# A change to a kernel

A Trainium2 kernel in raw Bass. Each change is traced through the code before it is run; then its result is given, and at the end why.

## The inputs

From the reference program:

~~~python
D_MODEL = 1024
BATCH = 1
SEQ = 256
DEPTH = 2
GDN_HEADS = 8
GDN_DK = 128
GDN_DV = 128
GDN_QK = GDN_HEADS * GDN_DK
GDN_WIDTH = GDN_HEADS * GDN_DV
GDN_CONV_CH = 2 * GDN_QK + GDN_WIDTH
CONV_WIDTH = 5
CHUNK = 64
DIFF_HEADS = 8
DIFF_DH = 64
DIFF_DV = 2 * DIFF_DH
DIFF_QK = DIFF_HEADS * 2 * DIFF_DH
DIFF_WIDTH = DIFF_HEADS * DIFF_DV
Q_BLOCK = 128
ROPE_THETA = 500000.0
ROPE_DIM = DIFF_DH // 4
EPS = 1e-6
_SEG = (GDN_QK, GDN_QK, GDN_WIDTH, 4 * GDN_HEADS, GDN_WIDTH,
        DIFF_QK, DIFF_QK, DIFF_WIDTH, DIFF_WIDTH, D_MODEL, D_MODEL)
N_IN = sum(_SEG)
SPLIT_IDX = tuple(sum(_SEG[:i + 1]) for i in range(len(_SEG) - 1))
DEPTH_2 = 1
MIX_WIDTH = D_MODEL
POOL_WIDTH = MIX_WIDTH // 2
POOL_WINDOWS = (2, 4, 8, 16)
N_POOL_GROUPS = len(POOL_WINDOWS)
POOL_GROUP_DIM = POOL_WIDTH // N_POOL_GROUPS
ATTN_WIDTH = MIX_WIDTH - POOL_WIDTH
HEAD_DIM = 64
N_ATTN_HEADS = ATTN_WIDTH // HEAD_DIM
DILATED_BRANCHES = ((128, 1), (512, 4), (2048, 16))
ATTN_BLOCK = 128
def setup_inputs(seed=0):
    out = dict(first_inputs(seed))
    for name, value in second_inputs(seed + 1).items():
        if name != "x":
            out[name + "_2"] = value
    return out
def setup_inputs(seed=0):
    import zlib
    import numpy as np
    out = dict(_drawn_inputs(seed))
    spreads = {}
    factors = {'diff_subln_w': 3.834,
     'b_router_2': 2.678,
     'b_gate_up_2': 8.0,
     'b_down_2': 8.0,
     'g_ple_2': 7.592}
    for name, (base, spread) in spreads.items():
        noise = np.random.default_rng([zlib.crc32(name.encode()), seed]).standard_normal(out[name].shape)
        drawn = base * np.exp(spread * noise) if base else spread * noise
        out[name] = __import__('jax').numpy.asarray(drawn.astype(out[name].dtype))
    for name, factor in factors.items():
        out[name] = (out[name] * factor).astype(out[name].dtype)
    return out
~~~

## The kernel

This version passes the check below. Parts that the changes do not touch are left out, as marked.

~~~python
import math
from contextlib import ExitStack
import numpy as np
import concourse.bass as bass
from concourse import mybir
F32 = mybir.dt.float32
I32 = mybir.dt.int32
ALU = mybir.AluOpType
ACT = mybir.ActivationFunctionType
AXX = mybir.AxisListType.X
P = 128
S = 256
NT = S // P
D = 1024
KC = D // P
DEPTH = 2
H = 8
PAIRS = 4
NB = 512
CH = 3 * D
CB = CH // P
TAPS = 5
PAD = TAPS // 2
AB = 3 * D
# ... lines 25 to 28 left out
BASE = 16
# ... lines 30 to 38 left out
ROPE_HALF = 8
NEG = -1e30
DIFF_SCALE = 64 ** -0.5
C_ID, C_TRI, C_STRICT, C_IOTA, C_LVL = 0, 128, 384, 512, 640
# ... lines 43 to 45 left out
C_MISC = C_ID16 + BASE
C_N = C_MISC + 12
V_NORM, V_MIX, V_FFN, V_PLE, V_FIN, V_POOL, V_N = 0, 16, 24, 32, 40, 48, 52
# ... lines 49 to 52 left out
def shape_constants():
# ... lines 54 to 94 left out
    return {"c_main": c, "c_band": band.reshape(S, 4 * S), "c_count": count.astype(np.float32), "c_bucket": oh}
def block_kernel(nc, a, out):
    ctx = ExitStack()
    with ctx:
        def sb(name, shape, dt=F32):
            return ctx.enter_context(nc.sbuf_tensor(name, shape, dt))
        sems = {}
        def s(name):
            if name not in sems:
# ... lines 104 to 112 stand in the diff
        def await_once(eng, signal):
            for name, signals in ONCE.items():
                if signal in signals:
                    eng.wait_ge(s(name), signals.index(signal) + 1)
# ... lines 117 to 121 left out
            def do(self, ins):
                self.n += 1
                ins.then_inc(self.sem, 1)
            def fence(self, but=0):
                self.eng.wait_ge(self.sem, self.base + self.n - but)
            def link(self, ins):
                self.do(ins)
                self.fence()
# ... lines 130 to 142 left out
        hT = sb("hT", [P, KC, S])
        c_main = sb("c_main_sb", [P, C_N])
        ident = c_main[:, C_ID:C_ID + P]
# ... lines 146 to 156 left out
        vec = sb("vec", [P, V_N])
        conv_wT = sb("conv_wT", [P, DEPTH * TAPS * CB])
# ... lines 159 to 163 left out
        lam_s, neg_lam = small[:, 28:32], small[:, 32:34]
        st_d, rs_d = small[:, 34:36], small[:, 36:38]
        cosb = sb("cosb", [P, NT, ROPE_HALF])
        sinb = sb("sinb", [P, NT, ROPE_HALF])
        wab = sb("wab", [P, DEPTH * KC * 4 * H])
        ab = sb("ab", [P, 4, NT, H])
        ab_t = sb("ab_t", [P, 3, 2, NT, H])
# ... lines 171 to 173 left out
        ea = sb("ea", [P, 2, H])
        R_GDN, R_SUB, R_ALOG, R_DT, R_LAM, R_N = 0, 128, 256, 272, 288, 544
        rows = sb("rows", [P, DEPTH * R_N])
        rounds_i = sb("rounds_i", [P, 1], I32)
        rel = sb("rel", [33, H])
        pos_i = sb("pos_i", [P, NT], I32)
        scratch = nc.dram_tensor("bias_scratch", (H, P, NB), F32).ap()
# ... lines 181 to 194 left out
        def wk(n, k=1):
            return view(W0 + int(n * NB), int(k * NB))
# ... lines 197 to 218 left out
            return bass.AP(one.tensor, one.offset, dims)
        Lc, Uc = (wk(10 + n).rearrange("p (d k c) -> p d k c", d=2, c=BASE) for n in range(2))
        Bc = [wk(n).rearrange("p (d k c) -> p d k c", d=2, c=BASE) for n in (12, 20)]
        tc = wk(21).rearrange("p (d k c) -> p d k c", d=2, c=BASE)
# ... lines 223 to 228 stand in the diff
        T_f, V_f = wk(2), wk(3)
        T, V = units(T_f), units(V_f)
        Lv = [units(wk(4 + q)) for q in range(TOP)]
        vbeta, kk2, us, wSt, qsoh = (units(wk(n)) for n in (7, 8, 9, 14, 15))
# ... lines 233 to 235 left out
        qkTh = wk(16)
# ... lines 237 to 268 left out
        gatesT = view(8672, 256)
# ... lines 270 to 280 left out
        pb = [ctx.enter_context(nc.psum_tensor(f"bank{n}", [P, NB], F32)) for n in range(8)]
        block = ctx.enter_context(nc.Block())
        LAYER_TILES, seen = [], [0] * SLOTS
        for pos in range(26):
# ... lines 285 to 305 left out
        def tile_read(l, pos):
# ... lines 307 to 310 left out
            if pos < 16:
                return "z_ps", l * 8 + 2 * (pos - 11)
            if pos < 24:
                return "merge_ps1", l * 8 + pos - 15
            return "xo_ps", l * 4 + pos - 21
        lay = "(k p) n -> p k n"
        @block.sync
        def _(sp):
# ... lines 319 to 336 stand in the diff
                    sp.wait_ge(s(read[slot][0]), read[slot][1])
                load(dst, src, f"w_in_slot{slot}")
                read[slot] = reader
            for l in range(DEPTH):
                for pos in range(26):
# ... lines 342 to 351 stand in the diff
                        sp.wait_ge(s("rows_stored"), 16 * (l + 1))
                        for rows_of, dst, name in ((0, E_all, "g_rows_in"), (4 * H, LT_all, "b_rows_in")):
                            load(dst.rearrange("p h u c -> p (h u c)"),
                                 rows_scratch[rows_of:rows_of + 4 * H, :].rearrange("(o r) c -> o (r c)", o=1).broadcast_to([P, 4 * H * P]), name)
                    if l == 0 and pos == 6:
                        sp.wait_ge(s("bias_rows"), H)
                        for h0, h1 in ((0, 5), (5, H)):
                            load(scratch[h0:h1].rearrange("h p n -> p h n"),
# ... lines 360 to 369 left out
            sp.wait_ge(s("x_added"), 4 * DEPTH)
# ... lines 371 to 375 left out
            for t in range(NT):
                src = bass.AP(scratch.tensor, 255 - t * P, [[NB - 1, P], [P * NB, H], [1, S]])
# ... lines 378 to 381 left out
            def expert(e, i, slots=range(6)):
                for j in slots:
                    if i is None and j in read:
                        sp.wait_ge(s(read[j][0]), read[j][1])
                    if j < 4:
                        src = gate_up_src[ds(e * D + j * 256, 256), :].rearrange("(p k) n -> p (k n)", k=2)
                    else:
                        src = down_src[ds(e * D + (j - 4) * 512, 512), :].rearrange("(p k) n -> p (k n)", k=4)
# ... lines 390 to 398 left out
            await_once(sp, "pooled")
# ... lines 400 to 424 left out
        def _(pe):
            def w_wait(l, pos):
# ... lines 427 to 429 left out
            def transpose16(src, n, ready=None, bank=0):
                for t in range(NT):
                    if ready:
                        pe.wait_ge(s(ready[0]), ready[1] + t * ready[2])
                    for kp in range(4):
                        for kk in range(2):
                            last = pe.transpose(pb[bank + kp][:, (2 * kk + t) * P:(2 * kk + t + 1) * P], src(t, 2 * kp + kk), ident)
                        if t == NT - 1:
                            last.then_inc(s("tr_ps"), 1)
                pe.wait_ge(s("tr_act"), 2 * (n + 1))
                pe.wait_ge(s("tr_dve"), 2 * (n + 1))
            def product(dst, lhs, w, n_k=KC):
                for k in range(n_k):
                    mm = pe.matmul(dst, lhs(k), w(k), start=(k == 0), stop=(k == n_k - 1))
                return mm
# ... lines 445 to 466 stand in the diff
                    if u >= 4:
                        pe.wait_ge(s("qkv_sb"), l * 12 + u - 3)
                    for b in range(2):
                        c = (2 * (u % 2) + b) * P
# ... lines 471 to 496 stand in the diff
                def norm_sums(i):
                    pe.wait_ge(s("qk_sq"), l * 8 + i + 1)
                    if i >= 2:
# ... lines 500 to 675 left out
                for g in range(2):
# ... lines 677 to 681 left out
                    for kind in range(2):
                        w = w_wait(l, 18 + 4 * g + kind)
                        src = (yaT, ybT)[kind]
# ... lines 685 to 690 left out
                for u in range(4):
                    t, g = divmod(u, 2)
                    w = w_wait(l, 24 + g)
                    product(pb[u][:, :], lambda k: mT[:, k, t * P:(t + 1) * P], lambda k: w[:, k, :]).then_inc(s("xo_ps"), 1)
# ... lines 695 to 752 left out
            def pooling():
# ... lines 754 to 759 left out
                mm.then_inc(once("pool_ps"), 1)
            def pool_mixing():
                await_once(pe, "pooled")
# ... lines 763 to 765 left out
                mm.then_inc(once("pmix_ps"), 1)
            def mix_out(u, parts):
                t, g = divmod(u, 2)
                slot = MIX_SLOTS[4 + g]
                if parts[0] == 0:
                    await_once(pe, "pmixed")
# ... lines 772 to 825 left out
            mm.then_inc(once("logits_ps"), 1)
            await_once(pe, "mask_sb")
# ... lines 828 to 831 left out
            pe.matmul(pb[1][:, 2 * NE:3 * NE], ones[:, :], msk[:, 1, :], start=False, stop=True).then_inc(once("rank_ps"), 1)
            await_once(pe, "gates_sb")
            for t in range(NT):
                mm = pe.transpose(pb[2][0:NE, t * P:(t + 1) * P], gates[:, t, :], ident)
            mm.then_inc(once("gatesT_ps"), 1)
            await_once(pe, "gatesT")
# ... lines 838 to 912 left out
            mm.then_inc(once("pT_ps"), 1)
            await_once(pe, "pT_sb")
# ... lines 915 to 917 left out
            for t in range(NT):
                for g in range(2):
                    if t == 0:
                        pe.wait_ge(s(f"w_in_slot{g}"), 16 * (LOADED[g] + 1 + n_items))
                    product(pb[2 * g + t][:, :], lambda k: hT[:, k, t * P:(t + 1) * P], lambda k: slot_w(g)[:, k, :]).then_inc(s("ple_ps"), 1)
# ... lines 923 to 925 left out
        def _(act):
# ... lines 927 to 930 left out
            def copies16(n, scale, bank=0):
                for j, kp in enumerate((0, 2)):
                    act.wait_ge(s("tr_ps"), 4 * n + kp + 1)
                    for kk in range(2):
                        k = 2 * kp + kk
                        dst, sc = scale(k)
                        last = act.activation(dst, pb[bank + kp][:, kk * S:(kk + 1) * S], ACT.Copy, scale=sc)
                    last.then_inc(s("tr_act"), 1)
# ... lines 939 to 945 left out
            def ss_rstd(steps):
                steps.link(act.activation(rstd, ss, ACT.Ln, bias=eps, scale=1.0 / D))
                act.activation(rstd, rstd, ACT.Exp, scale=-0.5).then_inc(s("rstd"), 1)
            def hT_with(at):
                return lambda k: (hT[:, k, :], vec[:, at(k)])
            for l in range(DEPTH):
# ... lines 952 to 964 stand in the diff
            for t in range(NT):
                act.wait_ge(s("x_in"), 16 * (t + 1))
                square_sum(t)
            await_once(act, "ones_set")
            for l in range(DEPTH):
                hb = l * H
# ... lines 971 to 996 stand in the diff
                        act.wait_ge(s("silu_sb"), l * 12 + u - 1)
                    act.activation(sgm[u % 2], conv_o[u % 2], ACT.Sigmoid).then_inc(s("sgm_sb"), 1)
                def unit_squares(i):
# ... lines 1000 to 1003 left out
                def unit_rnorms(i):
# ... lines 1005 to 1009 left out
                    act.activation(qk_rn[i % 2], qk_rn[i % 2], ACT.Exp, scale=-0.5).then_inc(s("qk_rn"), 1)
                def decay_exp(n):
                    for u in range(4):
                        c = n + u * H
                        last = act.activation(E_all[:, n, u, :], E_all[:, n, u, :], ACT.Relu, bias=gcum[:, c:c + 1], scale=-1.0)
                    last.then_inc(s("gd_diff"), 1)
                    act.wait_ge(s("gd_diff"), hb + n + 1)
                    act.activation(E_all[:, n], E_all[:, n], ACT.Exp, scale=-1.0).then_inc(s("gd_ex"), 1)
                for u in range(12):
                    if l == 0 and u in (7, 8):
# ... lines 1020 to 1025 stand in the diff
                unit_squares(1)
                sigmoid_unit(11)
                act.preload_act_table_set("natural_log_exp_and_others")
                act.wait_ge(s("gcum_cp"), l + 1)
                act.activation(eg[:, :], gcum[:, :], ACT.Exp)
                act.activation(gend[:, :], gend[:, :], ACT.Exp).then_inc(s("gcum_sb"), 1)
# ... lines 1032 to 1046 left out
                def level_copy(n, q):
                    act.wait_ge(s("gd_v_ps"), (hb + n) * TOP + q + 1)
                    act.activation(V, units(pb[V_BANK[q]][:, :]), ACT.Copy).then_inc(s("gd_vcopy"), 1)
                def uw_copies(n):
                    act.wait_ge(s("gd_uw_ps"), hb + n + 1)
                    act.activation(wT, units(pb[7][:, 0:2 * P]), ACT.Copy).then_inc(s("gd_uw_sb"), 1)
                    act.activation(us, units(pb[2][:, :]), ACT.Copy).then_inc(s("gd_uw_sb"), 1)
                def state_copy(n):
                    act.wait_ge(s("gd_s_ps"), hb + n + 1)
                    act.activation(St, units(pb[7][:, 2 * P:4 * P]), ACT.Copy).then_inc(s("gd_s_sb"), 1)
                def query_state(n):
                    act.wait_ge(s("gd_ws_ps"), hb + n + 1)
                    for d in range(2):
                        c = n + (1 + d) * H
                        last = act.activation(qs[:, d, :], pb[2][:, (2 + d) * P:(3 + d) * P], ACT.Copy, scale=eg[:, c:c + 1])
                    last.then_inc(s("gd_qs"), 1)
                def chunk_rstd(n):
# ... lines 1064 to 1068 left out
                    act.activation(rs_o, rs_o, ACT.Exp, scale=-0.5).then_inc(s("gd_rs"), 1)
                def attention_squares(n):
                    act.wait_ge(s("at_o_ps"), hb + n + 1)
                    for t in range(NT):
                        last = act.activation(pm[:, 0, t, 0:P], pb[5][:, t * P:(t + 1) * P], ACT.Square, accum_out=st_d[:, t:t + 1])
                    last.then_inc(s("at_ss"), 1)
                def attention_rstd(n):
                    act.wait_ge(s("at_ss"), hb + n + 1)
                    in_head.link(act.activation(rs_d, st_d, ACT.Ln, bias=eps, scale=1.0 / P))
                    act.activation(rs_d, rs_d, ACT.Exp, scale=-0.5).then_inc(s("at_rs"), 1)
                def attention_qkT(n):
                    act.wait_ge(s("at_qkT_ps"), hb + n + 1)
                    act.activation(qkTh, pb[4][:, :], ACT.Copy).then_inc(s("at_qkT"), 1)
                def attention_exps(n):
                    act.wait_ge(s("at_max"), hb + n + 1)
                    for m in range(2):
                        for t in range(NT):
                            i = 2 * m + t
                            last = act.activation(pm[:, m, t, :], pb[5 + m][:, t * S:(t + 1) * S], ACT.Exp,
                                                  bias=nmx[:, i:i + 1], scale=DIFF_SCALE, accum_out=ssum[:, i:i + 1])
                    last.then_inc(s("at_exp"), 1)
# ... lines 1090 to 1095 left out
                def z_last():
                    in_head.fence()
                    act.activation(mz, mz, ACT.Exp, scale=-1.0).then_inc(s("z_exp"), 1)
                for n in range(H):
# ... lines 1100 to 1120 left out
                    act.activation(aT, units(pb[4][:, :]), ACT.Copy).then_inc(s("at_pT"), 1)
# ... lines 1122 to 1130 left out
                def gate_exps(g, t):
# ... lines 1132 to 1138 left out
                    for m in range(2):
                        last = act.activation(mg[2 * t + m], mg[2 * t + m], ACT.Exp, scale=-1.0)
                    last.then_inc(s("merge_exp"), 1)
# ... lines 1142 to 1148 left out
                for t in range(NT):
                    act.wait_ge(s("x_added"), 4 * l + 2 * (t + 1))
                    square_sum(t)
            me.start(0)
            await_once(act, "mix_gain")
# ... lines 1154 to 1162 left out
            for t in range(NT):
                act.activation(r12[:, t:t + 1], rstd2[:, t:t + 1], ACT.Copy, scale=rstd[:, t:t + 1]).then_inc(s("r12"), 1)
            act.wait_ge(s("r12"), NT)
            def z2_copy(i):
                act.wait_ge(s("z2_ps"), i + 1)
                act.activation(z2[:, (i // 2 + 1) % 4, 0, :], pb[i % 4][:, :], ACT.Copy, scale=r12[:, 0:1]).then_inc(s("z2_sb_act"), 1)
            def pair_qk(i):
# ... lines 1170 to 1172 left out
                act.activation(qkT2, pb[4][:, :], ACT.Copy).then_inc(s("at_qkT"), 1)
            def pair_exps(i):
                act.wait_ge(s("at_max"), DEPTH * H + i + 1)
                for j in range(4):
                    p_j = p2[i % 2][:, j * S:(j + 1) * S]
                    last = act.activation(p_j, p_j, ACT.Exp, bias=nmx[:, j:j + 1])
                last.then_inc(s("at_exp"), 1)
            def pair_aT(i):
# ... lines 1181 to 1183 left out
                for m in range(2):
                    last = act.activation(aT2[:, 4 * m:4 * m + 4, :], units(pb[(7, 0)[m]][:, :]), ACT.Copy)
                last.then_inc(s("at_pT"), 1)
            def pair_oT(i):
                act.wait_ge(s("at_qkT_ps"), DEPTH * H + PAIRS + i + 1)
                act.activation(mixT[:, 4 + i, :], pb[4][:, 0:S], ACT.Copy).then_inc(s("at_qkT"), 1)
# ... lines 1190 to 1198 left out
            await_once(act, "pool_ps")
            act.activation(pooledT[:, 0:NB], pb[2][:, :], ACT.Copy)
            act.activation(pooledT[:, NB:2 * NB], pb[3][:, :], ACT.Copy).then_inc(once("pooled"), 1)
            await_once(act, "pmix_ps")
            for g in range(4):
                last = act.activation(mixT[:, g, :], pb[2 + g // 2][:, (g % 2) * S:(g % 2 + 1) * S], ACT.Copy,
                                      scale=vec[:, V_POOL + g:V_POOL + g + 1])
            last.then_inc(once("pmixed"), 1)
# ... lines 1207 to 1218 left out
            await_once(act, "top_neg")
            for t in range(NT):
                last = act.activation(gates[:, t, :], logits[:, t, :], ACT.Exp, bias=rt[:, t:t + 1])
            last.then_inc(once("gate_exp"), 1)
            await_once(act, "gatesT_ps")
            act.activation(gatesT[0:NE, :], pb[2][0:NE, 0:2 * P], ACT.Copy).then_inc(once("gatesT"), 1)
            def gathered(n):
                act.wait_ge(s("gather_ps"), n)
                act.activation(Xs, pb[3][:, :], ACT.Copy).then_inc(s("X_sb"), 1)
            def turned(n):
                act.wait_ge(s("XT_ps"), n)
                act.activation(XT, pb[3][:, :].rearrange("p (c h t) -> p c h t", c=4, h=2), ACT.Copy).then_inc(s("XT_sb"), 1)
# ... lines 1231 to 1236 left out
            with act.Fori(0, n_items) as i:
# ... lines 1238 to 1242 left out
                act.activation(ysb, pb[2][:, :], ACT.Copy).then_inc(s("y_sb"), 1)
            act.preload_act_table_set("natural_log_exp_and_others")
            await_once(act, "pT_ps")
            act.activation(pT, pb[3][:, :].rearrange("p (k t) -> p k t", k=2), ACT.Copy).then_inc(once("pT_sb"), 1)
            copies16(10, lambda k: (hT[:, k, :], vec[:, V_PLE + k:V_PLE + k + 1]))
            row_rstd(me, xn3, "x_moe")
            def last_rstd(t):
# ... lines 1250 to 1252 left out
                act.activation(rstd[:, t:t + 1], rstd[:, t:t + 1], ACT.Exp, scale=-0.5).then_inc(s("rstd"), 1)
            for u in range(4):
# ... lines 1255 to 1257 left out
                act.activation(pl[u], pl[u], ACT.Exp, scale=-1.0).then_inc(s("ple_exp"), 1)
# ... lines 1259 to 1262 left out
        def _(dve):
# ... lines 1264 to 1269 left out
            def copies16(n, scale, bank=0):
                for kp in (1, 3):
                    dve.wait_ge(s("tr_ps"), 4 * n + kp + 1)
                    for kk in range(2):
                        dst, sc = scale(2 * kp + kk)
                        src = pb[bank + kp][:, kk * S:(kk + 1) * S]
                        last = dve.tensor_copy(dst, src) if sc is None else dve.tensor_scalar(dst, src, sc, None, ALU.mult)
                    last.then_inc(s("tr_dve"), 1)
            def normed(dst, n, row, signal):
                dve.wait_ge(s("rstd"), n)
                for t in range(NT):
                    dve.scalar_tensor_tensor(dst[:, t, :], x[:, t, :], rstd[:, t:t + 1], row, ALU.mult, ALU.mult).then_inc(s(signal), 1)
            me.do(dve.memset(small[:, :], EPS))
            me.do(dve.memset(ones[:, :], 1.0))
            me.do(dve.memset(rel[32:33, :], 1.0))
            me.fence()
            me.link(dve.memset(one1, 1.0))
# ... lines 1287 to 1293 stand in the diff
                me.link(dve.tensor_tensor(ang, cosb[:, :, 0:1].broadcast_to([P, NT, ROPE_HALF]),
                                          inv_freq.unsqueeze(1).broadcast_to([P, NT, ROPE_HALF]), ALU.mult))
                MAGIC = 1.5 * 2.0 ** 23
                TWO_PI = (6.28125, 0.00193500518798828125, 2 * math.pi - 6.28125 - 0.00193500518798828125)
                for dst, quarter in ((sinb, 0.0), (cosb, 0.25)):
                    me.link(dve.tensor_scalar(turn, ang, 1.0 / (2 * math.pi), quarter, ALU.mult, ALU.add))
                    me.link(dve.tensor_scalar(turn, turn, MAGIC, None, ALU.add))
                    me.link(dve.tensor_scalar(turn, turn, MAGIC, None, ALU.subtract))
                    me.link(dve.scalar_tensor_tensor(dst[:, :, :], turn, -TWO_PI[0], ang, ALU.mult, ALU.add))
                    me.link(dve.scalar_tensor_tensor(dst[:, :, :], turn, -TWO_PI[1], dst[:, :, :], ALU.mult, ALU.add))
                    me.link(dve.scalar_tensor_tensor(dst[:, :, :], turn, -TWO_PI[2], dst[:, :, :], ALU.mult, ALU.add))
                    if quarter:
                        me.link(dve.tensor_scalar(dst[:, :, :], dst[:, :, :], math.pi / 2, None, ALU.add))
# ... lines 1307 to 1313 stand in the diff
                    me.link(dve.tensor_tensor(lam_p[:, 0:128].rearrange("p (a c) -> p a c", a=2), lp[:, :, 0, :], lp[:, :, 1, :], ALU.mult))
                    me.link(dve.tensor_reduce(lam_s[:, 2 * l:2 * l + 2], lam_p[:, 0:128].rearrange("p (a c) -> p a c", a=2), AXX, ALU.add))
                    sub = rows[:, l * R_N + R_SUB:l * R_N + R_SUB + P]
                    me.link(dve.tensor_scalar(sub, sub, one_lam[:, l:l + 1], None, ALU.mult))
                dve.tensor_scalar(lam_s, lam_s, 1.0, None, ALU.mult).then_inc(once("lam_sums"), 1)
            def lambda_ends():
                await_once(dve, "lam_exp")
                lam2 = lam_s.rearrange("p (l a) -> p l a", a=2)
# ... lines 1322 to 1325 left out
            for l in range(DEPTH):
                hb = l * H
                copies16(4 * l, lambda k: (hT[:, k, :], vec[:, l * KC + V_NORM + k:l * KC + V_NORM + k + 1]), 4)
                dve.wait_ge(s("rstd"), l + 1)
                for t in range(NT):
# ... lines 1331 to 1356 stand in the diff
                                      rr.unsqueeze(1).broadcast_to([P, 2, S]), ALU.mult).then_inc(s("qkv_sb"), 1)
                def conv_unit(u):
                    dve.wait_ge(s("qkv_sb"), l * 12 + u + 1)
                    if u >= 2:
                        dve.wait_ge(s("silu_sb"), l * 12 + u - 1)
                    for j in range(TAPS):
                        for m in range(2):
                            b = 2 * u + m
                            src, dst = conv_b[:, b, j:j + S], conv_o[u % 2][:, m * S:(m + 1) * S]
# ... lines 1366 to 1371 left out
                            ins = dve.scalar_tensor_tensor(dst, src, w, dst, ALU.mult, ALU.add)
                            if j == TAPS - 1 and m == 1:
# ... lines 1374 to 1376 left out
                def silu_unit(u):
                    dve.wait_ge(s("sgm_sb"), l * 12 + u + 1)
                    dve.tensor_tensor(qkv_unit(u), conv_o[u % 2].rearrange("p (b c) -> p b c", b=2),
# ... lines 1380 to 1388 stand in the diff
                        silu_unit(u - 1)
                    if u == 2:
                        dve.wait_ge(s("gcum_ps"), l + 1)
                        in_layer.link(dve.tensor_copy(gcum[:, :], pb[5][:, 0:32]))
                        dve.tensor_tensor(gend[:, :], pb[5][:, 32:64], gcum[:, :], ALU.subtract).then_inc(s("gcum_cp"), 1)
                        in_layer.do(dve.tensor_copy(gp[:, 0:32].rearrange("p (h u) -> p u h", u=4), gcum.rearrange("p (u h) -> p u h", u=4)))
                        dve.tensor_copy(gp[:, 32:64].rearrange("p (h u) -> p u h", u=4),
                                        ab[:, 0:2].rearrange("p d t h -> p (d t) h")).then_inc(s("gp_sb"), 1)
# ... lines 1397 to 1402 stand in the diff
                    x1, x2 = v4[:, :, :, 0:ROPE_HALF], v4[:, :, :, ROPE_HALF:2 * ROPE_HALF]
                    for t in range(NT):
                        cs = cosb[:, t:t + 1, :].broadcast_to([P, 16, ROPE_HALF])
                        sn = sinb[:, t:t + 1, :].broadcast_to([P, 16, ROPE_HALF])
# ... lines 1407 to 1423 left out
                def gram_decay(n):
# ... lines 1425 to 1430 left out
                    dve.tensor_tensor(E4, E4, kk4[:, 1:2].broadcast_to([P, 2, NT, P]), ALU.mult).then_inc(s("gd_kkd"), 1)
# ... lines 1432 to 1438 left out
                def invert_base(n0, n1):
                    a, b = 2 * n0, 2 * n1
                    in_layer.link(dve.tensor_copy(Uc[:, :, a:b, :], id16.unsqueeze(1).unsqueeze(1).broadcast_to([P, 2, b - a, BASE])))
                    def row_copies(i):
                        w = BASE - 1 - i
                        for d in range(2):
                            row, lo = (i, i + 1) if d == 0 else (BASE - 1 - i, 0)
# ... lines 1446 to 1505 left out
                def beta_kv(n):
                    kv = units(pb[4][:, :])
                    dve.wait_ge(s("gd_kv_ps"), hb + n + 1)
                    dve.tensor_tensor(vbeta.rearrange("p (d t) c -> p d t c", d=2),
                                      kv.rearrange("p (s t) c -> p s t c", s=2)[:, 1:2].broadcast_to([P, 2, NT, P]),
                                      ab[:, 0:2, :, n:n + 1].broadcast_to([P, 2, NT, P]), ALU.mult).then_inc(s("gd_vb"), 1)
# ... lines 1512 to 1627 left out
                def gate_merge(g, t):
# ... lines 1629 to 1633 left out
                    dve.tensor_tensor(qb[:, t, g * NB:(g + 1) * NB], mg[2 * t], mg[2 * t + 1], ALU.add).then_inc(s("merged"), 1)
# ... lines 1635 to 1648 left out
                    dve.tensor_tensor(xs, xs, pb[u][:, :], ALU.add).then_inc(s("x_added"), 1)
# ... lines 1650 to 1719 left out
            dve.tensor_scalar(rt[:, 0:2].unsqueeze(2), top8[:, :, 0:1], -1.0, None, ALU.mult).then_inc(once("top_neg"), 1)
# ... lines 1721 to 1726 left out
            src, dst = m_eq, pre0
            for sh in (1, 2, 4, 8, 16):
                r2.do(dve.tensor_copy(dst[:, :, 0:sh], src[:, :, 0:sh]))
                r2.link(dve.tensor_tensor(dst[:, :, sh:NE], src[:, :, sh:NE], src[:, :, 0:NE - sh], ALU.add))
                src, dst = dst, (pre1 if dst is pre0 else pre0)
# ... lines 1732 to 1734 left out
            dve.tensor_tensor(msk, msk, m_gt, ALU.add).then_inc(once("mask_sb"), 1)
# ... lines 1736 to 1852 left out
~~~

## The check

Each version is built for the chip and then run in the instruction-level simulator with its race detector on. The run must end, and the outputs must be finite and agree with the reference within bounds. A version can fail by a data race, a semaphore race, a deadlock, NaN or inf, wrong values, a read of memory that it has not written, or a refusal by the build. The simulator fills memory that was never written with NaN and refuses most reads of bytes that still belong to an earlier tile. The race detector takes semaphore waits and drains, with what follows from them, as order. Queue order serves between TensorE's matmuls and transposes, except in the row-tile case below; on another engine it does not order a compute instruction's write after an earlier compute instruction's read, whatever the distance. It also counts as data races, when nothing orders them, two engines on one PSUM bank and 32-partition quadrant, reads included; two matmuls from different row tiles of one tiling mode into one bank and quadrant; and two Pool instructions in which different Q7 cores both read or both write the same 16 partitions, the cores being counted from each operand's start partition. A wait on an engine's compute instruction covers its earlier compute instructions. Most reads of SBUF or PSUM bytes last written under another tensor's name are refused, padding included.

## Change 1, to the kernel above

~~~diff
--- before.py
+++ after.py
@@ -104,9 +104,9 @@
                 sems[name] = ctx.enter_context(nc.semaphore(name))
             return sems[name]
         ONCE = {
-            "pe_once": ("vec_ps", "pool_ps", "pmix_ps", "logits_ps", "rank_ps", "gatesT_ps", "pT_ps"),
-            "act_once": ("vec_sb", "lam_exp", "sincos", "pooled", "pmixed", "gate_exp", "gatesT", "pT_sb"),
-            "dve_once": ("ones_set", "mix_gain", "lam_sums", "angles", "top_neg", "mask_sb", "gates_sb"),
+            "pe_once": ("vec_ps", "taps_ps", "gain_ps", "pool_ps", "pmix_ps", "logits_ps", "rank_ps", "gatesT_ps", "pT_ps"),
+            "act_once": ("vec_sb", "taps_sb", "lam_exp", "sincos", "gain_sb", "pooled", "pmixed", "gate_exp", "gatesT", "pT_sb"),
+            "dve_once": ("ones_set", "lam_sums", "angles", "mix_gain", "top_neg", "mask_sb", "gates_sb"),
         }
         def once(signal):
             return next(s(name) for name, signals in ONCE.items() if signal in signals)
@@ -223,6 +223,7 @@
         gp, gpT = wk(15)[:, 0:64], wk(15)[0:64, 64:64 + P]
         rr_in, rr = wk(16, 0.5).rearrange("p (t c) -> p t c", t=NT), wk(16.5, 0.5)
         bucket = wk(13)[0:33, :]
+        gains = wk(8)[0:V_N - V_MIX, 0:P]
         bias_at = [17, 18, 19, 20, 21, 10, 11, 12]
         Us_f = [wk(n) for n in range(2)]
         Us = [units(f) for f in Us_f]
@@ -319,18 +320,16 @@
             def load(dst, src, name, **kw):
                 sp.dma_start(dst, src, **kw).then_inc(s(name), 16)
             load(c_main[:, C_ID:C_TRI], a["c_main"][:, C_ID:C_TRI], "vec_in")
+            load(wk(0)[V_NORM:V_MIX, 0:P], a["norm_w"].rearrange("l (k p) -> (l k) p", p=P), "vec_in")
             for t in range(NT):
                 load(x[:, t, :], a["x"][0, t * P:(t + 1) * P, :], "x_in")
-            load(wk(0)[V_NORM:V_MIX, 0:P], a["norm_w"].rearrange("l (k p) -> (l k) p", p=P), "vec_in")
-            for row, name in ((V_MIX, "g_mix_2"), (V_FFN, "g_ffn_2"), (V_PLE, "g_ple_2"), (V_FIN, "final_norm_w")):
-                src = a[name] if name != "final_norm_w" else a[name].rearrange("(l n) -> l n", l=1)
-                load(wk(0)[row:row + 8, 0:P], src.rearrange("l (k p) -> (l k) p", p=P), "vec_in")
-            load(wk(0)[V_POOL:V_N, 0:P], a["pool_scale_2"].rearrange("l (k p) -> (l k) p", p=P), "vec_in")
             for l in range(DEPTH):
-                load(wk(0)[0:TAPS * CB, (1 + l) * P:(2 + l) * P], a["conv_w"][l].rearrange("w (b p) -> (w b) p", p=P), "vec_in")
-            for l in range(DEPTH):
-                load(wab[:, l * 256:(l + 1) * 256].rearrange("p (k n) -> p k n", k=KC),
-                     a["w_in"][l, :, AB:AB + 4 * H].rearrange(lay, p=P), "wab_in")
+                load(wk(0)[0:TAPS * CB, (1 + l) * P:(2 + l) * P], a["conv_w"][l].rearrange("w (b p) -> (w b) p", p=P), "x_in")
+            def gain_rows():
+              for row, name in ((V_MIX, "g_mix_2"), (V_FFN, "g_ffn_2"), (V_PLE, "g_ple_2"), (V_FIN, "final_norm_w")):
+                  src = a[name] if name != "final_norm_w" else a[name].rearrange("(l n) -> l n", l=1)
+                  load(gains[row - V_MIX:row - V_MIX + 8, :], src.rearrange("l (k p) -> (l k) p", p=P), "vec_in")
+              load(gains[V_POOL - V_MIX:V_N - V_MIX, :], a["pool_scale_2"].rearrange("l (k p) -> (l k) p", p=P), "vec_in")
             read = {}
             def load_tile(dst, src, slot, reader):
                 if slot in read:
@@ -342,10 +341,14 @@
                     slot = LAYER_TILES[pos][0]
                     load_tile(slot_w(slot), tile_src(l, pos).rearrange(lay, p=P), slot, tile_read(l, pos))
                     if l == 0 and pos == 0:
-                        load(c_main[:, C_TRI:C_N], a["c_main"][:, C_TRI:C_N], "const_in")
-                        load(pos_i[:, :], a["positions"][0].rearrange("(t p) -> p t", p=P), "const_in", allow_slow_non_contiguous=True)
+                        for n in range(DEPTH):
+                            load(wab[:, n * 256:(n + 1) * 256].rearrange("p (k n) -> p k n", k=KC),
+                                 a["w_in"][n, :, AB:AB + 4 * H].rearrange(lay, p=P), "wab_in")
+                    if l == 0 and pos == 1:
+                        load(c_main[:, C_TRI:C_MISC], a["c_main"][:, C_TRI:C_MISC], "const_in")
                         load(rel[0:32, :], a["rel_bias_2"], "const_in")
                         load(bucket, a["c_bucket"], "const_in")
+                        gain_rows()
                     if pos == 5:
                         sp.wait_ge(s("gpT_sb"), l + 1)
                         load(rows_scratch, gpT, "rows_stored")
@@ -445,22 +448,25 @@
             def blk(ap):
                 return lambda t, k: ap[:, t, k * P:(k + 1) * P]
             await_once(pe, "ones_set")
-            pe.wait_ge(s("vec_in"), 16 * (7 + DEPTH))
-            pe.transpose(pb[0][:, 0:V_N], wk(0)[0:V_N, 0:P], ident[0:V_N, 0:V_N])
+            pe.wait_ge(s("vec_in"), 16 * 2)
+            pe.transpose(pb[0][:, 0:V_MIX], wk(0)[0:V_MIX, 0:P], ident[0:V_MIX, 0:V_MIX]).then_inc(once("vec_ps"), 1)
+            pe.wait_ge(s("x_in"), 16 * (NT + DEPTH))
             for l in range(DEPTH):
                 last = pe.transpose(pb[1][:, l * P:l * P + TAPS * CB], wk(0)[0:TAPS * CB, (1 + l) * P:(2 + l) * P],
                                     ident[0:TAPS * CB, 0:TAPS * CB])
-            last.then_inc(once("vec_ps"), 1)
+            last.then_inc(once("taps_ps"), 1)
             for l in range(DEPTH):
                 hb = l * H
-                transpose16(blk(x), 4 * l, ("x_added", 4 * l - 2, 2) if l > 0 else ("x_in", 16, 16), 4)
+                transpose16(blk(x), 4 * l, ("x_added", 4 * l - 2, 2) if l > 0 else None, 4)
+                def ab_product():
+                    for t in range(NT):
+                        mm = product(pb[6][:, t * 32:(t + 1) * 32], lambda k: hT[:, k, t * P:(t + 1) * P],
+                                     lambda k: wab[:, l * 256 + k * 32:l * 256 + (k + 1) * 32])
+                    mm.then_inc(s("ab_ps"), 1)
                 if l == 0:
-                    await_once(pe, "vec_sb")
-                    pe.wait_ge(s("wab_in"), 16 * DEPTH)
-                for t in range(NT):
-                    mm = product(pb[6][:, t * 32:(t + 1) * 32], lambda k: hT[:, k, t * P:(t + 1) * P],
-                                 lambda k: wab[:, l * 256 + k * 32:l * 256 + (k + 1) * 32])
-                mm.then_inc(s("ab_ps"), 1)
+                    await_once(pe, "taps_sb")
+                else:
+                    ab_product()
                 for u in range(12):
                     if u % 2 == 0:
                         w = w_wait(l, u // 2)
@@ -471,26 +477,32 @@
                         mm = product(pb[u % 4][:, b * S:(b + 1) * S], lambda k: w[:, k, c:c + P], lambda k: hT[:, k, :])
                     mm.then_inc(s("qkv_ps"), 1)
                     if u == 0:
+                        if l == 0:
+                            pe.wait_ge(s("wab_in"), 16 * DEPTH)
+                            ab_product()
                         pe.wait_ge(s("rr_in"), NT * (l + 1))
                         for t in range(NT):
                             mm = pe.matmul(pb[4][:, t * P:(t + 1) * P], rr_in[:, t, :], ident, start=True, stop=True)
                         mm.then_inc(s("rr_ps"), 1)
                     elif l == 0 and u in (6, 7):
-                        pe.wait_ge(s("const_in"), 16 * 4)
+                        pe.wait_ge(s("const_in"), 16 * 3)
                         for h in range(4 * (u - 6), 4 * (u - 5)):
                             if h >= 2:
                                 pe.wait_ge(s("bias_rows"), h - 1)
                             pe.matmul(pb[(4, 7)[h % 2]][:, :], rel[:, h:h + 1].broadcast_to([33, P]), bucket,
                                       start=True, stop=True).then_inc(s("bias_ps"), 1)
-                    if u == 1:
+                    if u == 2:
                         pe.wait_ge(s("g_sb"), l + 1)
                         if l == 0:
-                            pe.wait_ge(s("const_in"), 16 * 4)
+                            pe.wait_ge(s("const_in"), 16 * 3)
                         for d in range(2):
                             g_d = ab[:, 2 + d, :, :].rearrange("p t h -> p (t h)")
                             pe.matmul(pb[5][:, d * 16:(d + 1) * 16], tri[:, d, :], g_d, start=True, stop=True)
                             mm = pe.matmul(pb[5][:, 32 + d * 16:32 + (d + 1) * 16], ones[:, :], g_d, start=True, stop=True)
                         mm.then_inc(s("gcum_ps"), 1)
+                    elif l == 0 and u == 3:
+                        pe.wait_ge(s("vec_in"), 16 * 7)
+                        pe.transpose(pb[6][:, 0:V_N - V_MIX], gains, ident[0:V_N - V_MIX, 0:V_N - V_MIX]).then_inc(once("gain_ps"), 1)
                     elif u == 4:
                         pe.wait_ge(s("gp_sb"), l + 1)
                         pe.transpose(pb[5][0:64, P:2 * P], gp, ident).then_inc(s("gpT_ps"), 1)
@@ -952,13 +964,16 @@
                 for off, n, src in ((R_ALOG, 16, a["a_log"][l:l + 1].rearrange("o d h -> o (d h)")),
                                     (R_DT, 16, a["dt_bias"][l:l + 1].rearrange("o d h -> o (d h)")),
                                     (R_LAM, 256, a["diff_lambda"][l:l + 1].rearrange("o d h -> o (d h)")),
-                                    (R_GDN, P, a["gdn_norm_w"][l:l + 1, :]), (R_SUB, P, a["diff_subln_w"][l:l + 1, :])):
+                                    (R_SUB, P, a["diff_subln_w"][l:l + 1, :]), (R_GDN, P, a["gdn_norm_w"][l:l + 1, :])):
                     act.dma_start(rows[:, l * R_N + off:l * R_N + off + n], src.broadcast_to([P, n])).then_inc(s("rows_in"), 16)
+            act.dma_start(c_main[:, C_MISC:C_N], a["c_main"][:, C_MISC:C_N]).then_inc(s("rows_in"), 16)
+            act.dma_start(pos_i[:, :], a["positions"][0].rearrange("(t p) -> p t", p=P), allow_slow_non_contiguous=True).then_inc(s("rows_in"), 16)
             act.preload_act_table_set("natural_log_exp_and_others")
             await_once(act, "vec_ps")
-            act.activation(vec[:, :], pb[0][:, 0:V_N], ACT.Copy)
+            act.activation(vec[:, 0:V_MIX], pb[0][:, 0:V_MIX], ACT.Copy).then_inc(once("vec_sb"), 1)
+            await_once(act, "taps_ps")
             act.activation(conv_wT[:, 0:TAPS * CB], pb[1][:, 0:TAPS * CB], ACT.Copy)
-            act.activation(conv_wT[:, TAPS * CB:2 * TAPS * CB], pb[1][:, P:P + TAPS * CB], ACT.Copy).then_inc(once("vec_sb"), 1)
+            act.activation(conv_wT[:, TAPS * CB:2 * TAPS * CB], pb[1][:, P:P + TAPS * CB], ACT.Copy).then_inc(once("taps_sb"), 1)
             await_once(act, "vec_sb")
             def square_sum(t):
                 in_layer.do(act.activation(kb[:, t, :], x[:, t, :], ACT.Square, accum_out=ss[:, t:t + 1]))
@@ -971,26 +986,25 @@
                 copies16(4 * l, lambda k: (hT[:, k, :], vec[:, l * KC + V_NORM + k:l * KC + V_NORM + k + 1]), 4)
                 in_layer.fence()
                 ss_rstd(in_layer)
+                if l == 0:
+                    await_once(act, "lam_sums")
+                    act.activation(lam_s, lam_s, ACT.Exp).then_inc(once("lam_exp"), 1)
+                    await_once(act, "angles")
+                    act.activation(cosb[:, :, :], cosb[:, :, :], ACT.Sin)
+                    act.activation(sinb[:, :, :], sinb[:, :, :], ACT.Sin).then_inc(once("sincos"), 1)
+                    act.preload_act_table_set("natural_log_exp_and_others")
                 act.wait_ge(s("ab_ps"), l + 1)
                 act.wait_ge(s("rstd"), l + 1)
                 for t in range(NT):
                     last = act.activation(ab[:, :, t, :], pb[6][:, t * 32:(t + 1) * 32].rearrange("p (c h) -> p c h", c=4),
                                           ACT.Copy, scale=rstd[:, t:t + 1])
                 last.then_inc(s("ab_sb"), 1)
-                if l == 0:
-                    act.wait_ge(s("rows_in"), 16 * 5 * DEPTH)
                 act.wait_ge(s("ab_neg"), l + 1)
                 in_layer.link(act.activation(ab_t[:, 1], ab_t[:, 1], ACT.Exp))
                 in_layer.do(act.activation(ab_t[:, 1], ab_t[:, 1], ACT.Ln, bias=one1))
                 in_layer.do(act.activation(ab[:, 0:2], ab[:, 0:2], ACT.Exp, scale=-1.0))
                 act.activation(ea[:, :, :], rows[:, l * R_N + R_ALOG:l * R_N + R_ALOG + 16].rearrange("p (d h) -> p d h", d=2),
                                ACT.Exp).then_inc(s("ab_exp"), 1)
-                if l == 0:
-                    await_once(act, "lam_sums")
-                    act.activation(lam_s, lam_s, ACT.Exp).then_inc(once("lam_exp"), 1)
-                    await_once(act, "angles")
-                    act.activation(cosb[:, :, :], cosb[:, :, :], ACT.Sin)
-                    act.activation(sinb[:, :, :], sinb[:, :, :], ACT.Sin).then_inc(once("sincos"), 1)
                 def sigmoid_unit(u):
                     act.wait_ge(s("conv_sb"), l * 12 + u + 1)
                     if u >= 2:
@@ -1020,6 +1034,9 @@
                         for h in range(4 * (u - 7), 4 * (u - 6)):
                             act.wait_ge(s("bias_ps"), h + 1)
                             act.activation(wk(bias_at[h]), pb[(4, 7)[h % 2]][:, :], ACT.Copy).then_inc(s("bias_rows"), 1)
+                    if l == 0 and u == 4:
+                        await_once(act, "gain_ps")
+                        act.activation(vec[:, V_MIX:V_N], pb[6][:, 0:V_N - V_MIX], ACT.Copy).then_inc(once("gain_sb"), 1)
                     if u > 0:
                         sigmoid_unit(u - 1)
                 unit_squares(0)
@@ -1287,7 +1304,6 @@
             dve.tensor_scalar(ones[:, 0:1], ones[:, 0:1], 1.0, None, ALU.mult).then_inc(once("ones_set"), 1)
             await_once(dve, "ones_set")
             await_once(dve, "vec_sb")
-            dve.tensor_tensor(vec[:, V_MIX:V_MIX + KC], vec[:, V_MIX:V_MIX + KC], vec[:, V_FIN:V_FIN + KC], ALU.mult).then_inc(once("mix_gain"), 1)
             def angle_rows():
                 me.link(dve.tensor_copy(cosb[:, :, 0:1], pos_i[:, :].unsqueeze(2)))
                 ang, turn = wk(5)[:, 0:16].rearrange("p (t c) -> p t c", t=NT), wk(5)[:, 16:32].rearrange("p (t c) -> p t c", t=NT)
@@ -1307,7 +1323,7 @@
                     me.link(dve.tensor_scalar(dst[:, :, :], dst[:, :, :], 3.141592, -3.141592, ALU.min, ALU.max))
                 dve.tensor_scalar(sinb[:, :, :], sinb[:, :, :], 1.0, None, ALU.mult).then_inc(once("angles"), 1)
             def lambda_sums():
-                dve.wait_ge(s("const_in"), 16 * 4)
+                dve.wait_ge(s("rows_in"), 16 * (5 * DEPTH + 2))
                 lam_p = wk(6)
                 for l in range(DEPTH):
                     lp = rows[:, l * R_N + R_LAM:l * R_N + R_LAM + 256].rearrange("p (a b c) -> p a b c", a=2, b=2)
@@ -1331,26 +1347,25 @@
                     dve.tensor_scalar(rr_in[:, t, :], ones[:, :], rstd[:, t:t + 1], None, ALU.mult).then_inc(s("rr_in"), 1)
                 in_layer.do(dve.memset(conv_b[:, 0:H, 0:PAD], 0.0))
                 in_layer.do(dve.memset(conv_b[:, 0:H, PAD + S:XC], 0.0))
-                dve.wait_ge(s("ab_sb"), l + 1)
-                if l == 0:
-                    dve.wait_ge(s("rows_in"), 16 * 5 * DEPTH)
-                z = ab[:, 2:4]
-                dt_row = rows[:, l * R_N + R_DT:l * R_N + R_DT + 16].rearrange("p (d h) -> p d h", d=2).unsqueeze(2).broadcast_to([P, 2, NT, H])
-                in_layer.link(dve.tensor_tensor(z, z, dt_row, ALU.add))
-                in_layer.do(dve.tensor_scalar(ab_t[:, 0], z, 0.0, None, ALU.max))
-                in_layer.link(dve.tensor_scalar(ab_t[:, 2], z, -1.0, None, ALU.mult))
-                dve.tensor_tensor(ab_t[:, 1], z, ab_t[:, 2], ALU.min).then_inc(s("ab_neg"), 1)
-                dve.wait_ge(s("ab_exp"), l + 1)
-                in_layer.do(dve.tensor_scalar(ab[:, 0:2], ab[:, 0:2], 1.0, None, ALU.add))
-                in_layer.link(dve.tensor_tensor(ab_t[:, 0], ab_t[:, 0], ab_t[:, 1], ALU.add))
-                in_layer.do(dve.reciprocal(ab[:, 0:2], ab[:, 0:2]))
-                in_layer.link(dve.tensor_scalar(ab_t[:, 0], ab_t[:, 0], -1.0, None, ALU.mult))
-                dve.tensor_tensor(z, ab_t[:, 0], ea[:, :, :].unsqueeze(2).broadcast_to([P, 2, NT, H]), ALU.mult).then_inc(s("g_sb"), 1)
                 if l == 0:
                     lambda_sums()
                     angle_rows()
                     lambda_ends()
                     await_once(dve, "sincos")
+                def decay_rates():
+                    dve.wait_ge(s("ab_sb"), l + 1)
+                    z = ab[:, 2:4]
+                    dt_row = rows[:, l * R_N + R_DT:l * R_N + R_DT + 16].rearrange("p (d h) -> p d h", d=2).unsqueeze(2).broadcast_to([P, 2, NT, H])
+                    in_layer.link(dve.tensor_tensor(z, z, dt_row, ALU.add))
+                    in_layer.do(dve.tensor_scalar(ab_t[:, 0], z, 0.0, None, ALU.max))
+                    in_layer.link(dve.tensor_scalar(ab_t[:, 2], z, -1.0, None, ALU.mult))
+                    dve.tensor_tensor(ab_t[:, 1], z, ab_t[:, 2], ALU.min).then_inc(s("ab_neg"), 1)
+                    dve.wait_ge(s("ab_exp"), l + 1)
+                    in_layer.do(dve.tensor_scalar(ab[:, 0:2], ab[:, 0:2], 1.0, None, ALU.add))
+                    in_layer.link(dve.tensor_tensor(ab_t[:, 0], ab_t[:, 0], ab_t[:, 1], ALU.add))
+                    in_layer.do(dve.reciprocal(ab[:, 0:2], ab[:, 0:2]))
+                    in_layer.link(dve.tensor_scalar(ab_t[:, 0], ab_t[:, 0], -1.0, None, ALU.mult))
+                    dve.tensor_tensor(z, ab_t[:, 0], ea[:, :, :].unsqueeze(2).broadcast_to([P, 2, NT, H]), ALU.mult).then_inc(s("g_sb"), 1)
                 def scale_unit(u):
                     dve.wait_ge(s("qkv_ps"), l * 12 + u + 1)
                     dve.tensor_tensor(qkv_unit(u), pb[u % 4][:, :].rearrange("p (b c) -> p b c", b=2),
@@ -1380,9 +1395,15 @@
                                       sgm[u % 2].rearrange("p (b c) -> p b c", b=2), ALU.mult).then_inc(s("silu_sb"), 1)
                 dve.wait_ge(s("rr_ps"), l + 1)
                 in_layer.link(dve.tensor_copy(rr, pb[4][:, 0:S]))
+                if l == 0:
+                    await_once(dve, "taps_sb")
+                if l > 0:
+                    decay_rates()
                 scale_unit(0)
                 for u in range(12):
                     conv_unit(u)
+                    if l == 0 and u == 0:
+                        decay_rates()
                     if u < 11:
                         scale_unit(u + 1)
                     if u > 0:
@@ -1397,6 +1418,9 @@
                     elif u == 5:
                         dve.wait_ge(s("gpT_ps"), l + 1)
                         dve.tensor_copy(gpT, pb[5][0:64, P:2 * P]).then_inc(s("gpT_sb"), 1)
+                    elif l == 0 and u == 6:
+                        await_once(dve, "gain_sb")
+                        dve.tensor_tensor(vec[:, V_MIX:V_MIX + KC], vec[:, V_MIX:V_MIX + KC], vec[:, V_FIN:V_FIN + KC], ALU.mult).then_inc(once("mix_gain"), 1)
                 silu_unit(11)
                 def rotate(t4):
                     v4 = t4.rearrange("p t (g c) -> p t g c", g=16)
~~~

### Trace

1. The diff, in order.
 - `ONCE`: new names `taps_ps`, `gain_ps`, `taps_sb`, `gain_sb`; `mix_gain` moves behind `angles`.
 - `gains` = `wk(8)[0:36, 0:P]`.
 - SP: `norm_w` goes ahead of x, taps move to `x_in`, gain rows go to `gains` on `vec_in`. `wab` loads at pos 0, and three `const_in` loads plus `gain_rows()` come at pos 1.
 - PE: separate vec and taps transposes; `ab_product` (bank 6) after u=0 in layer 0; gcum at u=2; gain transpose into bank 6 at u=3.
 - ACT: `C_MISC` and `pos_i` loads on `rows_in`; vec copy split; lambda and sine work ahead of the ab copy; gain copy at u=4.
 - DVE: `mix_gain` at u=6; `lambda_sums` waits `rows_in`; `decay_rates()` after `conv_unit(0)` in layer 0 and before `scale_unit(0)` in layer 1; a `taps_sb` wait.

2. Once counts. `await_once` waits for index+1. PE issues vec_ps, taps_ps, gain_ps: 1, 2, 3, then pool_ps 4. ACT issues vec_sb 1, taps_sb 2, lam_exp 3, sincos 4, gain_sb 5 (inside u=4), then pooled 6. DVE issues ones_set 1, lam_sums 2, angles 3, mix_gain 4 (u=6), then top_neg 5. Each tuple matches its engine's code order.

3. DMA counts. `vec_in`: ident and norm_w give 32; four gain loads and one pool load bring it to 112 = 16*7. `x_in`: 2 x + 2 taps = 64 = 16*(NT+DEPTH). `const_in`: C_TRI:C_MISC, rel, bucket = 48. `rows_in`: 10 + 2 = 192 = 16*(5*DEPTH+2). `wab_in` stays at 32. No printed wait asks for more than arrives.

4. Can `vec_in >= 32` be met by the gain loads instead of norm_w? The Trainium skill's DMA page warns that two DMAs in flight on one semaphore can fill each other's count. All are SP loads; the first two are issued first, and the gain loads follow x, taps, two weight tiles, wab and consts. The known-good version has the same shape in `act.wait_ge(s("x_in"), 16 * (t + 1))`: at t=0 it waits 16 with both x loads unguarded on one queue, and the check accepted that. This shows what the check tolerates, not that silicon is safe. A residual risk remains for a C verdict.

5. Start of layer 0. Norm rows sit at `wk(0)[0:16, 0:128]`, taps at columns 128 to 383, rows 0 to 119. PE waits `vec_in` before the first and `x_in` 64 before the second. The latter also covers both x tiles for `transpose16` with `ready` None. Banks: vec in 0, taps in 1, x in 4 to 7. ACT reads bank 0 while PE may write bank 1: separate banks. Before u=0 writes bank 0 and u=1 bank 1, PE executes `await_once(pe, "taps_sb")`, and that ACT increment covers the earlier vec copy.

6. Is vec written before use? `copies16(0)` reads columns 0 to 7, and layer 1 reads 8 to 15, all within `vec[:, 0:V_MIX]`. ACT and DVE both await vec_sb. `conv_wT` is first read in `conv_unit(0)`, behind DVE's new taps_sb wait.

7. Can anything overwrite staged taps in `wk(0)` before PE reads them? DVE's memsets in the layer loop and its rr_in writes follow `rstd`; that ACT increment follows the taps copy, which follows taps_ps. ACT's `square_sum` also follows it.

8. Constants. inv_freq and one_lam need the misc columns, and the cosb copy needs pos_i: both are under DVE's `rows_in` 192 in `lambda_sums`, which precedes `angle_rows`. The removed row waits: `decay_rates` comes later on DVE, so dt_row is covered. ACT's ea read follows `ab_neg`, sent by DVE after that wait. DVE's lost const_in wait matters for id16: by `invert_base`, DVE has passed gcum_ps, which PE sends after const_in 48. In layer 0 the PE wait at u=2 precedes the tri reads, and bucket is read at u=6.

9. Layer 0 for a cycle. ACT: copies16, ss_rstd, waits lam_sums. DVE: rstd, rr_in, lambda_sums (needs DMA only), angles, waits lam_exp and sincos; ACT supplies both without needing ab. PE after u=0 waits wab_in, issues ab_ps and then rr_ps. DVE takes rr_ps, scale_unit(0), conv_unit(0), then ab_sb; ACT has it from ab_ps, then ab_neg and ab_exp exchange, and g_sb rises. PE at u=2 waits g_sb, which DVE sends before scale_unit(1); PE u=1 and u=2 use banks 1 and 2 and need no DVE result. DVE u=2 needs qkv_ps 4 for scale_unit(3), from PE u=3, and gcum_ps, from PE u=2. PE u=4 waits gp_sb, sent in DVE u=2. No cycle.

10. Does SP starve PE? const and gain loads go out at pos 1, without waiting on compute. SP's gpT_sb wait at pos 5 comes after that tile's own load. It rests on DVE u=5 and PE u=4, using tiles 0 to 2. The bias_rows wait at pos 6 needs PE u=7, tile 3. Layer 1: ab_product runs before the loop, ACT copies it, and DVE decays before scale_unit(0); g_sb 2 is ready for u=2.

11. Bank 6. ab results occupy columns 0:64. The gain transpose at u=3 overwrites 0:36. ACT's ab read precedes ab_sb, then g_sb, which PE awaited at u=2. ACT's gain copy is ahead of `unit_squares(0)`, so qk_sq, awaited by `norm_sums`, covers it whichever bank that uses. At u=6 and 7 the bias products use banks 4 and 7.

12. Operands. gains is [36,128], ident [36,36], output [128,36] fp32: legal. `vec[:, V_MIX:V_N]` is 36 columns. DVE at u=6 awaits gain_sb 5 and multiplies columns 16:24 by 40:48. ACT later awaits mix_gain 4, covering its own gain write too. Rows: 8*4+4 = 36, indices 0, 8, 16, 24, 32, all filled.

13. Does `wk(8)` collide in layer 0? Printed early users are wk(0), 5, 6, 13, 15, 16, 17 to 21 and 10 to 12; kk2 takes wk(8) in the head phase, after gain_ps. The placements of conv_o, sgm and conv_b are left out, so an overlap is neither shown nor excluded.

14. Steps counts. decay_rates keeps five links or dos per kind in both layers; only its place changes, and in_layer's total per layer stays equal. gp's read of `ab[:, 0:2]` is behind the last link of decay_rates, which counts the reciprocal.

15. Weighing. No certain fault appears. The riskiest new access is PE's gain transpose into bank 6 over ab, closed by `pe.wait_ge(s("g_sb"), l + 1)` at u=2. Remaining doubts are the shared `vec_in` count and the unseen neighbours of wk(8). The forecast is a pass.

Verdict before the run: it passes the check (chance of passing: 77 in 100).

### Result

The version failed with a semaphore race.

~~~text
SemaphoreRace: SP (I-65) increments semaphore 100:vec_in from 32 to 48 and is not ordered after PE (I-316)'s wait for it >= 32, which can be met by SP (I-52) (incremented it to 16), SP (I-53) (incremented it to 32) and also by SP (I-53) (incremented it to 32) and this update: on hardware the wait may pass after either.
~~~

## Trying a fix

Step 4 raised this risk: the first gain load's update, `vec_in` 32 to 48, can help meet PE's wait for 32 meant for I-52 and I-53. Moving all five gain loads to `const_in` makes both semaphores' waits full counts: 32 and 16 * 8, without stalling SP.

~~~diff
--- before.py
+++ after.py
@@ -329,6 +329,6 @@
               for row, name in ((V_MIX, "g_mix_2"), (V_FFN, "g_ffn_2"), (V_PLE, "g_ple_2"), (V_FIN, "final_norm_w")):
                   src = a[name] if name != "final_norm_w" else a[name].rearrange("(l n) -> l n", l=1)
-                  load(gains[row - V_MIX:row - V_MIX + 8, :], src.rearrange("l (k p) -> (l k) p", p=P), "vec_in")
-              load(gains[V_POOL - V_MIX:V_N - V_MIX, :], a["pool_scale_2"].rearrange("l (k p) -> (l k) p", p=P), "vec_in")
+                  load(gains[row - V_MIX:row - V_MIX + 8, :], src.rearrange("l (k p) -> (l k) p", p=P), "const_in")
+              load(gains[V_POOL - V_MIX:V_N - V_MIX, :], a["pool_scale_2"].rearrange("l (k p) -> (l k) p", p=P), "const_in")
             read = {}
             def load_tile(dst, src, slot, reader):
@@ -486,5 +486,5 @@
                         mm.then_inc(s("rr_ps"), 1)
                     elif l == 0 and u in (6, 7):
-                        pe.wait_ge(s("const_in"), 16 * 3)
+                        pe.wait_ge(s("const_in"), 16 * 8)
                         for h in range(4 * (u - 6), 4 * (u - 5)):
                             if h >= 2:
@@ -495,5 +495,5 @@
                         pe.wait_ge(s("g_sb"), l + 1)
                         if l == 0:
-                            pe.wait_ge(s("const_in"), 16 * 3)
+                            pe.wait_ge(s("const_in"), 16 * 8)
                         for d in range(2):
                             g_d = ab[:, 2 + d, :, :].rearrange("p t h -> p (t h)")
@@ -502,5 +502,5 @@
                         mm.then_inc(s("gcum_ps"), 1)
                     elif l == 0 and u == 3:
-                        pe.wait_ge(s("vec_in"), 16 * 7)
+                        pe.wait_ge(s("const_in"), 16 * 8)
                         pe.transpose(pb[6][:, 0:V_N - V_MIX], gains, ident[0:V_N - V_MIX, 0:V_N - V_MIX]).then_inc(once("gain_ps"), 1)
                     elif u == 4:
~~~

`vec_in` now ends at 32, the count PE awaits, so no later update can meet that wait. `const_in` gets three constant and five gain loads, 128, and all three printed waits ask for 128. SP issues them at pos 1 without waiting on compute, so u=2 cannot deadlock on them. A left-out wait on either semaphore, or an unseen tenant of `wk(8)`, is the remaining risk; a pass is more likely than not. Chance of passing: 80 in 100.

The patched version passed the check.

The run confirms that the reported race is gone; the patched version was not run on a chip. The patch cures the fault, because each wait on `vec_in` or `const_in` that is printed now asks for a full total. One side effect is that `gcum` at u=2 now also waits for the gain rows. The wait at u=3 repeats the u=2 wait.

## Why change 1 failed

The message reports an increment that can help meet PE's wait for 32. An increment that a wait does not count is safe when it is ordered after the wait, or after the increments that the wait counts. The first gain load's increment is ordered after neither. Before the change, PE's `pe.wait_ge(s("vec_in"), 16 * (7 + DEPTH))` asked for all nine loads on the semaphore, so no later one existed.

A chip can be harmed. The Trainium skill's DMA page adds that HWDGE posts 16 − k at once. Taken as written, the eight-row gain patterns give k = 8, so eight counts need no data, and PE could transpose rows that have not landed. That needs a load still in flight behind the intervening DMAs (not run).

The trace in hindsight. Step 4 asked the right question, then weighed it by analogy with `act.wait_ge(s("x_in"), 16 * (t + 1))` and kept only a residual risk. The analogy was not traced. In the passing kernel ACT reached that wait after `vec_sb`, behind PE's full-total wait on `vec_in`, whose later loads were issued after x. That likely protected it. In the changed version nothing from PE's wait reaches SP before `gain_rows()`, and SP does not wait for the two counted loads either.

Step 3 found 112 and 32 side by side, but tested only that enough arrives, not that a partial wait excludes later increments. Step 15 then ranked the bank 6 transpose as the riskiest access and found no certain fault, although the unordered increment on `vec_in` was already visible in the code.

Step 14 miscounts: `decay_rates` has four `in_layer.link` and three `in_layer.do` calls, not five of each. Its conclusion that the layer's total is unchanged stands.

Step 10 says that `gpT_sb` rests on tiles 0 to 2. DVE at u=5 runs `scale_unit(6)` before the gpT copy, and that call waits for PE's u=6, which uses tile 3. Tile 3 is loaded before the wait at pos 5, so the conclusion of no starvation stands.

To carry over. When a wait asks for only part of a semaphore's total, as after a change that splits a batch of DMAs, check that every later increment is ordered after that wait or after the increments that it counts, unless earlier waits already order it before that wait. Issue order on the queue supplies neither.
